# A change to a kernel

A Trainium2 kernel in raw Bass. Each change is traced through the code before it is run; then its result is given, and at the end why.

## The inputs

From the reference program:

~~~python
D_MODEL = 1024
BATCH = 1
SEQ = 256
DEPTH = 1
DEC_BATCH = 8
DEC_SEQ = 1
PAST_LEN = 2048
PAGE_SIZE = 128
N_MEM = 256
CHUNK = 128
A_GROUPS = 4
A_GROUP_DIM = 128
A_WIDTH = A_GROUPS * A_GROUP_DIM
B_PAIRS = ((128, 1), (512, 4), (2048, 16))
B_HEADS_PER_GROUP = 4
B_HEADS = B_HEADS_PER_GROUP * len(B_PAIRS)
B_HEAD_DIM = 64
B_WIDTH = B_HEADS * B_HEAD_DIM
B_OUT = B_HEADS_PER_GROUP * B_HEAD_DIM
BAND_BLOCK = 128
C_HEADS = 4
C_HEAD_DIM = 128
C_WIDTH = C_HEADS * C_HEAD_DIM
N_BRANCH = 3
REL_BUCKETS = 32
REL_MAX_DIST = 2048
N_EXPERTS = 32
TOP_K = 4
D_FF = D_MODEL
SWIGLU_LIMIT = 7.0
SWIGLU_ALPHA = 1.702
MOE_BLOCK = 128
EPS = 1e-6
NEG_INF = -1e30
IN_SPLITS = (B_WIDTH, 2 * B_WIDTH, 3 * B_WIDTH, 3 * B_WIDTH + A_WIDTH, 3 * B_WIDTH + 2 * A_WIDTH, 3 * B_WIDTH + 2 * A_WIDTH + C_WIDTH)
IN_WIDTH = 3 * B_WIDTH + 2 * A_WIDTH + C_WIDTH + N_BRANCH * D_MODEL
kernel_name = 'hybrid_gmlp_dilated_moe_step'
~~~

The reference program's inputs, by name, type and shape:

~~~text
x_prompt: float32 [1, 256, 1024]
x_sample: float32 [8, 1, 1024]
cache_win0_kv: float32 [1, 8, 128, 2, 4, 64]
cache_win1_kv: float32 [1, 8, 512, 2, 4, 64]
cache_win2_kv: float32 [1, 8, 2048, 2, 4, 64]
cache_mem_kv: float32 [1, 8, 256, 2, 4, 128]
mem_prompt: float32 [1, 256, 1024]
rel_bias: float32 [32, 12]
norm_mix: float32 [1, 1024]
norm_mem: float32 [1, 1024]
w_in: float32 [1, 1024, 6912]
ln_v_g: float32 [1, 512]
ln_v_b: float32 [1, 512]
w_spatial: float32 [1, 4, 128, 128]
b_spatial: float32 [1, 4, 128]
w_mem_kv: float32 [1, 1024, 1024]
w_branch_a: float32 [1, 512, 1024]
w_branch_b: float32 [1, 256, 1024]
w_branch_c: float32 [1, 512, 1024]
w_out: float32 [1, 1024, 1024]
norm_ffn: float32 [1, 1024]
w_router: float32 [1, 1024, 32]
b_router: float32 [1, 32]
w_gate_up: float32 [1, 32, 1024, 2048]
b_gate_up: float32 [1, 32, 2048]
w_down: float32 [1, 32, 1024, 1024]
b_down: float32 [1, 32, 1024]
norm_final: float32 [1024]
~~~

## The kernel

This version passes the check below. Parts that the changes do not touch are left out, as marked.

~~~python
import math
from contextlib import ExitStack
import concourse.bass as bass
import numpy as np
from concourse import mybir
F32 = mybir.dt.float32
F32R = mybir.dt.float32r
BF16 = mybir.dt.bfloat16
I32 = mybir.dt.int32
U32 = mybir.dt.uint32
ALU = mybir.AluOpType
ACT = mybir.ActivationFunctionType
AX = mybir.AxisListType
P = 128
D = 1024
KD = D // P
SEQ = 256
NS = 8
NT = SEQ + NS
TILES = ((0, 128), (128, 128), (256, NS))
PAIRS = ((128, 1), (512, 4), (2048, 16))
NG = len(PAIRS)
HPG = 4
NH = NG * HPG
HD = 64
BW = NH * HD
REL_BUCKETS = 32
REL_MAX_DIST = 2048
AG = 4
NM = 256
CH = 4
CD = 128
E = 32
TOPK = 4
EPS = 1e-6
NEG = -1e30
LIMIT = 7.0
ALPHA = 1.702
C_SCALE = 1.0 / math.sqrt(CD)
B_SCALE = 1.0 / math.sqrt(HD)
SLOTS = 64
PASSES = -(-NT // SLOTS)
CHUNKS = KD + KD // 2
RAW = 8
HALVES = 2 * KD
SPLIT = 4
PARTS = 3
HANK = 384
QO, KO, VO, UO, ZO, CO, GO = 0, BW, 2 * BW, 3 * BW, 3 * BW + 512, 3 * BW + 1024, 3 * BW + 1536
def t5_bucket(dist):
    dist = np.maximum(np.asarray(dist), 0)
    exact = REL_BUCKETS // 2
    ratio = np.log(np.maximum(dist, exact) / exact) / math.log(REL_MAX_DIST / exact)
    large = np.minimum(exact + (ratio * (REL_BUCKETS - exact)).astype(np.int32), REL_BUCKETS - 1)
    return np.where(dist < exact, dist, large).astype(np.int32)
# ... lines 56 to 76 left out
    def cols(w, a, b):
        return w[0, :, a:b].rearrange("(k p) c -> p k c", p=P)
    def whole(w, p):
        return w[0].rearrange("(k p) c -> p k c", p=p)
# ... lines 81 to 126 left out
ROTATING = {"vec", "wsp", "rel", "sbias", "memT", "kc", "xT", "vc", "kct", "q", "k", "v", "kt", "qc", "qs", "qcs", "vts",
            "selfb", "sk", "skc", "zv", "zu", "vat", "sp", "p", "g", "ssum", "sv", "wo", "hT", "rt", "pos"}
LAST_USE = {("kc", 3): 0, ("vc", 1): 1, ("q", 3): 2, ("k", 1): 3, ("k", 5): 4, ("v", 2, 0): 5, ("v", 2, 1): 6, ("qc", 3): 7,
# ... lines 130 to 136 left out
def here(nc):
    return nc.sbuf_base
def build(nc, I, C, O):
# ... lines 140 to 145 left out
    with ExitStack() as ctx:
        def sb(name, shape, dt=F32):
            return ctx.enter_context(nc.sbuf_tensor(name, shape, dt))
        def sem(name):
            return ctx.enter_context(nc.semaphore(name))
        scratch = sb("scratch", [P, 4 * 2048])
        split = nc.alloc_sbuf_tensor_at("split", [P, SPLIT, 2, D], F32R, offset=here(nc) - 4 * 2048 * 4)
        ring = sb("ring", [P, 8 * 2048])
        def block_view(name, p=P):
            n = block_at[name] % 4
            k = blocks[block_at[name]][1].shape[1]
            c = blocks[block_at[name]][1].shape[2]
            return ring[0:p, n * 4096:n * 4096 + k * c].rearrange("p (k c) -> p k c", k=k)
        def chunk_slot(k):
            return 2 + k % 4 if k < KD else (k - 2) % RAW
        def chunk_view(k):
            s = chunk_slot(k)
            return ring[:, s * 2048:(s + 1) * 2048]
        kv_b = [scratch[:, n * 1792:n * 1792 + 768].rearrange("p (g c) -> p g c", g=NG) for n in range(2)]
        kv_c = [scratch[:, n * 1792 + 768:(n + 1) * 1792].rearrange("p (t c) -> p t c", t=2) for n in range(2)]
        probs = [scratch[:, 3584 + n * 768:3584 + (n + 1) * 768] for n in range(2)]
        probs_t = [scratch[:, 5120 + n * 768:5120 + (n + 1) * 768] for n in range(2)]
# ... lines 168 to 171 left out
        merged_at = here(nc)
# ... lines 173 to 182 left out
        kc = sb("kc", [P, CH * NM + 2 * 1024])
# ... lines 184 to 187 left out
        bT_all = sb("bT", [P, HPG * NT])
# ... lines 189 to 192 left out
        ident, triu, before, flip, valid = (sq[:, 0:P], sq[:, P:2 * P], sq[:, 2 * P:3 * P], sq[:, 3 * P:4 * P],
                                            sq[:, 4 * P:4 * P + 3])
# ... lines 195 to 210 left out
        flat = merged[:, :, :].rearrange("p k t -> p (k t)")
# ... lines 212 to 226 left out
        br = sb("br", [P, E])
        flat_qk = qk[:, :, :].rearrange("p a b -> p (a b)")
        xr = flat_qk[:, 0:3 * D].rearrange("p (t c) -> p t c", t=3)
        h_low = flat_qk[0:SLOTS, 0:2 * D]
        gate = flat_qk[0:SLOTS, 2 * D:3 * D]
        xparts = kvt[:].bitcast(BF16).rearrange("p (a t c) -> p a t c", a=PARTS, t=3)
        brow = kc[0:E, 0:3 * D]
        up, sig, y_tok = (kc[0:SLOTS, n * D:(n + 1) * D] for n in range(3))
        bias = va[:, :, :].rearrange("p t c -> p (t c)").bitcast(BF16)
        gfin = qcT[:, :, :].rearrange("p a b -> p (a b)")[:, 0:D]
        gT = bT_all[0:SLOTS, 0:NT]
        sel_g = bT_all[:, 264:456].rearrange("p (t s) -> p t s", t=3)
        sel_p = bT_all[:, 456:552].bitcast(BF16).rearrange("p (t s) -> p t s", t=3)
        sel_b = bT_all[:, 552:616].bitcast(BF16)
        xg = wsp[:, :, :].rearrange("p a b -> p (a b)").rearrange("p (k s) -> p k s", k=KD)
        xsplit = nc.alloc_sbuf_tensor_at("xsplit", [P, KD, 2 * SLOTS], F32R, offset=merged_at)
        actT = flat[:, 1024:1536].rearrange("p (k s) -> p k s", k=KD)
        small = uT[:, :, :].rearrange("p a b -> p (a b)")
        lg = small[:, 0:96].rearrange("p (t e) -> p t e", t=3)
        mx8 = small[:, 96:120].rearrange("p (t e) -> p t e", t=3)
# ... lines 247 to 251 left out
        gw = small[:, 672:768].rearrange("p (t e) -> p t e", t=3)
        posm = small[:, 768:768 + 99].rearrange("p (t e) -> p t e", t=3)
# ... lines 254 to 257 left out
        psum = ctx.enter_context(nc.psum_tensor("psum", [P, 8 * 512], F32))
        bank = [psum[:, n * 512:(n + 1) * 512] for n in range(4)]
        wide = [psum[:, (4 + 2 * n) * 512:(6 + 2 * n) * 512] for n in range(2)]
        p_h, p_y, p_x, p_s = psum[:, 0:4 * 512], wide[0], wide[0][:, 0:512], (wide[1][:, 0:512], wide[1][:, 512:1024])
        rel_rows = nc.dram_tensor("rel_rows", [NG, HPG, HANK], F32)
        s_sq, s_vecr, s_wsp, s_rel, s_sels, s_lnw, s_bsp, s_w00 = (sem("in_" + n) for n in (
            "square", "vectors", "wsp", "rel", "sample", "lnw", "bsp", "w00"))
# ... lines 265 to 267 left out
        s_chunk_in = [sem(f"chunk_in{n}") for n in range(RAW)]
        s_down_used = sem("down_used")
# ... lines 270 to 277 left out
        s_kvout, s_kvcout, s_vaout = sem("out_kv"), sem("out_memkv"), sem("out_chunk_v")
# ... lines 279 to 282 left out
        s_tmax, s_texp = sem("top_shifted"), sem("top_exp")
        s_accout = sem("experts_summed")
        s_dve, s_act = sem("dve_step"), sem("act_step")
        s_p, s_pg, s_selb, s_gath, s_xf, s_xhi, s_xg, s_hi, s_lo, s_split_used, s_low, s_gate, s_sig, s_actv, s_aturn, s_actT, s_ytok, \
            s_gturn, s_gT, s_scat, s_acc, s_loop, s_y, s_upg = (sem("moe_" + n) for n in (
                "select", "gated_select", "bias_select", "gathered", "x_rows", "x_high", "x_split", "high", "low", "split_used",
                "h_low", "gate", "sigmoid", "act", "act_turned", "actT", "y_tok", "g_turned", "gT", "scattered", "added", "dve_step", "y", "up_times_gate"))
        s_bhi, s_bmid, s_bias, s_bres, s_parts, s_pstep = (sem("bias_" + n) for n in ("high", "mid", "done", "rest", "x_parts", "x_step"))
        s_iota = sem("iota")
        s_carry = sem("waits_carried")
        s_finj, s_fin, s_finT = sem("final_turned"), sem("final_rows"), sem("final_added")
        def taken(eng, *s):
            eng.wait_ge(s_taken[job[s] % 3], job[s] // 3 + 1)
        block = ctx.enter_context(nc.Block())
        @block.sync
        def _(sp):
# ... lines 299 to 308 left out
            def shift(g, bs):
                w = PAIRS[g][0]
                src = caches[g][0, bs, 1:w].rearrange("b w a h c -> b (w a h c)")
                dst = O[6 + g][0, bs, 0:w - 1].rearrange("b w a h c -> b (w a h c)")
                sp.dma_start(dst, src).then_inc(s_copy, 16)
# ... lines 314 to 328 left out
            def chunk(e, k):
                s = chunk_slot(k)
                if k < KD:
                    src = I["w_gate_up"][0, e, k * P:(k + 1) * P, :]
                    dst = chunk_view(k)
                else:
                    r = (k - KD) * 2 * P
                    src = I["w_down"][0, e, r:r + 2 * P, :].rearrange("(j p) c -> p j c", p=P)
                    dst = chunk_view(k).rearrange("p (j c) -> p j c", j=2)
                sp.dma_start(dst, src).then_inc(s_chunk_in[s], 16)
            def chunk_dyn(e, k):
                s = chunk_slot(k)
                if k < KD:
                    src = I["w_gate_up"][0, bass.ds(e, 1), k * P:(k + 1) * P, :].rearrange("e p c -> p (e c)")
                    dst = chunk_view(k)
                else:
                    r = (k - KD) * 2 * P
                    src = I["w_down"][0, bass.ds(e, 1), r:r + 2 * P, :].rearrange("e (j p) c -> p (e j) c", p=P)
                    dst = chunk_view(k).rearrange("p (j c) -> p j c", j=2)
                sp.dma_start(dst, src).then_inc(s_chunk_in[s], 16)
            ORDER = (0, 1, 2, 3, 4, 5, 8, 9, 10, 11, 6, 7)
            for k in ORDER:
                if k < KD and k >= 4:
                    sp.wait_ge(s_lo, 2 * (k - 3))
                else:
                    sp.wait_ge(s_job, last_job[{2: 17, 4: 18, 6: 19, 0: 20}[chunk_slot(k) // 2 * 2]])
                chunk(0, k)
            def one_expert(n32, e):
                for k in ORDER:
                    if k >= KD:
                        sp.wait_ge(s_down_used, n32 * 4 + (k - KD + 1 - 4))
                    elif k >= 4:
                        sp.wait_ge(s_lo, n32 * HALVES + 2 * (k - 3))
                    else:
                        sp.wait_ge(s_lo, n32 * HALVES + (2 * (k + 5) - HALVES))
                    chunk_dyn(e, k)
            with sp.Fori(1, E) as e:
                one_expert(e, e)
            sp.wait_ge(s_done["posm"], 1)
            flag = sp.value_load(over[0:1, 0:1], min_val=0, max_val=NT)
            with sp.If(flag > SLOTS):
# ... lines 370 to 390 left out
            def stream(n):
                b, a = n % NS, n // NS
                if n >= 2:
                    pool.wait_ge(s_kv_used, n - 1)
                for g, (w, dil) in enumerate(PAIRS):
                    src = caches[g][0, b, :, a].rearrange("(j r) h c -> j r (h c)", r=dil)[:, 0, :]
                    pool.dma_start(kv_b[n % 2][:, g, :], src).then_inc(s_kvin[n % 2], 16)
                src = I["cache_mem_kv"][0, b, :, a].rearrange("(t p) h c -> p t (h c)", p=P)
                pool.dma_start(kv_c[n % 2], src).then_inc(s_kvin[n % 2], 16)
# ... lines 400 to 425 left out
        def _(pe):
            def mm(out, lhsT, rhs, start=True, stop=True, **kw):
                return nc.tensor.matmul(out, lhsT, rhs, start=start, stop=stop, **kw)
            def turn(out, in_, n):
                return nc.tensor.transpose(out, in_, ident[0:n, 0:n])
            landed = set()
            def weights(name):
                n = block_at[name]
                if name not in landed:
                    pe.wait_ge(s_block_in[n % 4], 16 * (n // 4 + 1))
                    landed.add(name)
                return block_view(name, blocks[n][1].shape[0])
            def wide_tile(out, w, m, rhs, kn=KD):
                for k in range(kn):
                    last = mm(out, w[:, k, m * P:(m + 1) * P], rhs[:, k, :], k == 0, k == kn - 1)
                return last
            def row_tile(out, lhs, w, t, n):
                t0, tn = TILES[t]
                for k in range(KD):
                    last = mm(out[0:tn, 0:n], lhs[:, k, t0:t0 + tn], w[:, k, 0:n], k == 0, k == KD - 1)
                return last
            pe.wait_ge(s_sq, 16)
            pe.wait_ge(s_done["ones"], 2)
            for s in steps:
# ... lines 450 to 624 left out
                elif kind == "hT":
                    k, = a
                    pe.wait_ge(s_done["xr"], 1)
                    for t, (t0, tn) in enumerate(TILES):
                        last = turn(o[:, t0:t0 + tn], xr[0:tn, t, k * P:(k + 1) * P], tn)
# ... lines 630 to 641 left out
                    last.then_inc(s_job, 1)
            for n in range(len(job) - 3, len(job)):
                pe.wait_ge(s_taken[n % 3], n // 3 + 1)
            def gather(count):
                pe.wait_ge(s_p, count)
                for k in range(KD):
                    for i in range(3 * PARTS):
                        t, tn = i // PARTS, TILES[i // PARTS][1]
                        last = mm(p_x[:, k * SLOTS:(k + 1) * SLOTS], xparts[0:tn, i % PARTS, t, k * P:(k + 1) * P], sel_p[0:tn, t, :],
                                  i == 0, i == 3 * PARTS - 1)
                last.then_inc(s_gath, 1)
            def scatter(n33, c):
                if c >= 2:
                    pe.wait_ge(s_acc, n33 * KD + (c - 1))
                mm(p_s[c % 2][:, 0:NT], y_tok[:, c * P:(c + 1) * P], gT).then_inc(s_scat, 1)
            def one_pass(b):
                gather(b * (E + 1) + 1)
                with pe.Fori(0, E) as i:
                    n33 = b * (E + 1) + i
                    n32 = b * E + i
                    for q in range(HALVES):
                        k, half = q // 2, q % 2
                        ho = p_h[:, half * D:(half + 1) * D]
                        if q == 0:
                            pe.wait_ge(s_xg, n33 + 1)
                        if q == 1:
                            pe.wait_ge(s_ytok, n33 + 1)
                            pe.wait_ge(s_gT, n33 + 1)
                        if 1 <= q <= KD:
                            scatter(n33, q - 1)
                        if q == KD + 4:
                            pe.wait_ge(s_acc, n33 * KD + KD)
                            pe.wait_ge(s_pg, n32 + 1)
                            pe.sem_inc(s_carry, 1)
                            for t, (t0, tn) in enumerate(TILES):
                                last = turn(p_s[1][0:SLOTS, t0:t0 + tn], sel_g[0:tn, t, :], tn)
                            last.then_inc(s_gturn, 1)
                        pe.wait_ge(s_lo, n32 * HALVES + (q + 1))
                        for part in range(2):
                            for n in range(2):
                                cs = slice(n * 512, (n + 1) * 512)
                                last = mm(ho[:, cs], xsplit[:, k, :], split[:, q % SPLIT, part, cs], k == 0 and part == 0,
                                          k == KD - 1 and part == 1, skip_group_check=True)
                        last.then_inc(s_split_used, 1)
                        if q == HALVES // 2:
                            pe.wait_ge(s_selb, n32 + 1)
                            for n in range(4):
                                mm(p_h[:, n * 512:(n + 1) * 512], sel_b[0:PARTS * E, :], bias[0:PARTS * E, n * 512:(n + 1) * 512], False, False,
                                   skip_group_check=True)
                    gather(n33 + 2)
                    pe.wait_ge(s_actv, n32 + 1)
                    pe.sem_inc(s_carry, 1)
                    for k in range(KD):
                        last = turn(p_s[0][:, k * SLOTS:(k + 1) * SLOTS], gate[:, k * P:(k + 1) * P], SLOTS)
                    last.then_inc(s_aturn, 1)
                    pe.wait_ge(s_actT, n32 + 1)
                    pe.wait_ge(s_xf, n33 + 2)
                    for k in range(KD):
                        c = KD + k // 2
                        if k % 2 == 0:
                            pe.wait_ge(s_chunk_in[chunk_slot(c)], n32 * 16 + 16)
                        w = chunk_view(c).rearrange("p (j c) -> p j c", j=2)[:, k % 2, :]
                        for n in range(2):
                            cs = slice(n * 512, (n + 1) * 512)
                            last = mm(p_y[0:SLOTS, cs], actT[:, k, :], w[:, cs], k == 0, k == KD - 1, skip_group_check=True)
                        if k == 0:
                            for n in range(2):
                                cs = slice(n * 512, (n + 1) * 512)
                                mm(p_y[0:SLOTS, cs], sel_b[0:PARTS * E, 0:SLOTS], bias[0:PARTS * E, 2 * D + n * 512:2 * D + (n + 1) * 512],
                                   False, False, skip_group_check=True)
                        if k % 2:
                            last.then_inc(s_down_used, 1)
                    pe.wait_ge(s_down_used, n32 * 4 + 4)
                    pe.sem_inc(s_y, 1)
                last33 = b * (E + 1) + E
                pe.wait_ge(s_ytok, last33 + 1)
                pe.wait_ge(s_gT, last33 + 1)
                for c in range(KD):
                    scatter(last33, c)
# ... lines 721 to 734 left out
        def _(dve):
            done = [0]
            def seq(ins):
                done[0] += 1
                ins.then_inc(s_dve, 1)
                dve.wait_ge(s_dve, done[0])
            def rms_scale(r, n, count):
                dve.wait_ge(s_ss, count)
                nc.vector.tensor_scalar(r, r, 1.0 / n, EPS, ALU.mult, ALU.add).then_inc(s_ms, 1)
            V = nc.vector
# ... lines 745 to 763 left out
            for s in steps:
# ... lines 765 to 769 left out
                    def ready(n=n):
                        dve.wait_ge(s_job, n + 1)
                    def own(n=n):
                        dve.wait_ge(s_taken[n % 3], n // 3 + 1)
# ... lines 774 to 952 left out
                elif kind == "g":
# ... lines 954 to 960 left out
                    if br_ == "a":
                        if m == 0:
                            taken(dve, "kct", 1)
                        V.tensor_scalar(merged[:, m, :], tmp[i % 2], 0.5, None, ALU.mult).then_inc(s_done["merged"], 1)
                    else:
                        seq(V.scalar_tensor_tensor(merged[:, m, :], tmp[i % 2], 0.5, merged[:, m, :], ALU.mult, ALU.add))
                        dve.sem_inc(s_done["merged"], 1)
                elif kind == "wo":
# ... lines 969 to 972 left out
                    xs = x1[0:tn, t, n2 * 512:(n2 + 1) * 512]
                    V.tensor_tensor(xs, xs, o[0:tn, :], ALU.add).then_inc(free, 1)
                elif kind == "norm_f":
                    rms_scale(stat[:, 24:27], D, 8)
                    dve.wait_ge(s_rt, 4)
                    seq(V.reciprocal(stat[:, 24:27], stat[:, 24:27]))
                    for t, (_, tn) in enumerate(TILES):
                        seq(V.tensor_scalar(xr[0:tn, t, :], x1[0:tn, t, :], stat[0:tn, 24 + t:25 + t], None, ALU.mult))
                    dve.sem_inc(s_done["xr"], 1)
                    seq(V.memset(small[:, 0:880], 0.0))
                    seq(V.memset(sel_b, 0.0))
                elif kind == "bias":
                    dve.wait_ge(s_bhi, 1)
                    V.tensor_tensor(brow, brow, bias[0:E, :], ALU.subtract).then_inc(s_bres, 1)
                    dve.wait_ge(s_bmid, 2)
                    V.tensor_tensor(bias[2 * E:3 * E, :], brow, flat_qk.bitcast(BF16)[0:E, 0:3 * D], ALU.subtract).then_inc(s_bias, 1)
                elif kind == "hT":
                    k, = a
                    ready()
                    V.tensor_scalar(merged[:, k, :], o[:, 0:NT], g_ffn[:, k:k + 1], None, ALU.mult).then_inc(free, 1)
                elif kind == "rt":
                    t, = a
# ... lines 995 to 999 left out
                elif kind == "top":
# ... lines 1001 to 1003 left out
                    seq(V.tensor_copy(idf, idx[:]))
                    V.tensor_tensor(gk, mx8[:, :, 0:TOPK], mx8[:, :, 0:1].to_broadcast([P, 3, TOPK]), ALU.subtract).then_inc(s_tmax, 1)
                    dve.wait_ge(s_texp, 1)
                    seq(V.tensor_reduce(gsum, gk, AX.X, ALU.add))
# ... lines 1008 to 1017 left out
                elif kind == "pos":
                    ready()
                    seq(V.memset(posm, -1.0))
                    seq(V.scalar_tensor_tensor(posm[:, :, 0:E], o[:, 0:3 * E].rearrange("p (t e) -> p t e", t=3), 1.0, msk, ALU.add, ALU.mult))
                    seq(V.tensor_scalar(posm[:, :, 0:E], posm[:, :, 0:E], -1.0, None, ALU.add))
                    seq(V.tensor_reduce(most, o[0:1, 3 * E:4 * E], AX.X, ALU.max))
                    V.tensor_copy(over[:], most).then_inc(free, 1)
                    own()
                    dve.sem_inc(s_done["posm"], 1)
# ... lines 1027 to 1029 left out
            for n in range(2):
                dve.wait_ge(s_pstep, n + 1)
                for t, (_, tn) in enumerate(TILES):
                    ins = V.tensor_tensor(xr[0:tn, t, :], xr[0:tn, t, :], xparts[0:tn, n, t, :], ALU.subtract)
                    done[0] += 1
                    ins.then_inc(s_dve, 1)
                dve.wait_ge(s_dve, done[0])
                dve.sem_inc(s_parts, 1)
            dve.wait_ge(s_pstep, 3)
            STEPS = 3
            def select_p(b, e):
                first = iota[:, b * SLOTS:(b + 1) * SLOTS] if isinstance(b, int) else iota[:, bass.ds(b * SLOTS, SLOTS)]
                place = posm[:, :, e:e + 1] if isinstance(e, int) else posm[:, :, bass.ds(e, 1)]
                V.tensor_tensor(sel_p, first.unsqueeze(1).to_broadcast([P, 3, SLOTS]), place.to_broadcast([P, 3, SLOTS]),
                                ALU.is_equal).then_inc(s_p, 1)
            def take_x(n33):
                dve.wait_ge(s_gath, n33 + 1)
                V.tensor_tensor(xg, p_x.rearrange("p (k s) -> p k s", k=KD), g_ffn.unsqueeze(2).to_broadcast([P, KD, SLOTS]),
                                ALU.mult).then_inc(s_xf, 1)
            def split_x(n33):
                dve.wait_ge(s_xhi, n33 + 1)
                V.tensor_tensor(xsplit[:, :, SLOTS:2 * SLOTS], xg, xsplit[:, :, 0:SLOTS].bitcast(F32), ALU.subtract).then_inc(s_xg, 1)
            def add_up(n33, c):
                dve.wait_ge(s_scat, n33 * KD + (c + 1))
                V.tensor_tensor(acc[:, c, :], p_s[c % 2][:, 0:NT], acc[:, c, :], ALU.add).then_inc(s_acc, 1)
            def one_pass(b):
                select_p(b, 0)
                V.memset(gT, 0.0).then_inc(s_gT, 1)
                take_x(b * (E + 1))
                dve.wait_ge(s_xf, b * (E + 1) + 1)
                V.memset(p_y[0:SLOTS, :], 0.0).then_inc(s_y, 1)
                split_x(b * (E + 1))
                with dve.Fori(0, E) as i:
                    n33 = b * (E + 1) + i
                    n32 = b * E + i
                    step = [0]
                    def link(ins):
                        step[0] += 1
                        ins.then_inc(s_loop, 1)
                        dve.wait_ge(s_loop, n32 * STEPS + step[0])
                    for q in range(HALVES):
                        w = chunk_view(q // 2)[:, (q % 2) * D:(q % 2 + 1) * D]
                        dve.wait_ge(s_hi, n32 * HALVES + (q + 1))
                        V.tensor_tensor(split[:, q % SPLIT, 1, :], w, split[:, q % SPLIT, 0, :].bitcast(F32), ALU.subtract).then_inc(s_lo, 1)
                        if q == 3:
                            dve.wait_ge(s_p, n33 + 1)
                            V.tensor_tensor(sel_g, sel_p, gw[:, :, bass.ds(i, 1)].to_broadcast([P, 3, SLOTS]), ALU.mult).then_inc(s_pg, 1)
                            dve.wait_ge(s_y, n33 + 1)
                            V.tensor_copy(sel_b[0:PARTS * E, 0:SLOTS],
                                          expert_row[:, bass.ds(i, 1)].to_broadcast([PARTS * E, SLOTS])).then_inc(s_selb, 1)
                            dve.wait_ge(s_pg, n32 + 1)
                            select_p(b, i + 1)
                        if 5 <= q < 5 + KD:
                            add_up(n33, q - 5)
                    dve.wait_ge(s_low, n32 * 2 + 1)
                    link(V.tensor_tensor(gate, p_h[0:SLOTS, 0:D], h_low[:, 0:D], ALU.add))
                    V.tensor_scalar(gate, gate, LIMIT, None, ALU.min).then_inc(s_gate, 1)
                    dve.wait_ge(s_low, n32 * 2 + 2)
                    link(V.tensor_tensor(up, p_h[0:SLOTS, D:2 * D], h_low[:, D:2 * D], ALU.add))
                    link(V.tensor_scalar(up, up, LIMIT, -LIMIT, ALU.min, ALU.max))
                    dve.wait_ge(s_gate, n32 + 1)
                    V.scalar_tensor_tensor(up, up, 1.0, gate, ALU.add, ALU.mult).then_inc(s_upg, 1)
                    take_x(n33 + 1)
                    dve.wait_ge(s_upg, n32 + 1)
                    dve.wait_ge(s_sig, n32 + 1)
                    V.tensor_tensor(gate, up, sig, ALU.mult).then_inc(s_actv, 1)
                    split_x(n33 + 1)
                    assert step[0] == STEPS
                for c in range(KD):
                    add_up(b * (E + 1) + E, c)
                dve.wait_ge(s_acc, b * ((E + 1) * KD) + (E + 1) * KD)
            one_pass(0)
            flag = dve.value_load(over[0:1, 0:1], min_val=0, max_val=NT)
# ... lines 1103 to 1106 left out
            for t, (_, tn) in enumerate(TILES):
                dve.wait_ge(s_finj, t + 1)
                V.tensor_tensor(x1[0:tn, t, :], x1[0:tn, t, :], wide[t % 2][0:tn, :], ALU.add).then_inc(s_finT, 1)
            rms_scale(stat[:, 28:31], D, 11)
            dve.wait_ge(s_rt, 5)
# ... lines 1112 to 1117 left out
        def _(act):
            A = nc.scalar
            done = [0]
            def seq(ins):
                done[0] += 1
                ins.then_inc(s_act, 1)
                act.wait_ge(s_act, done[0])
# ... lines 1125 to 1139 left out
            def squares(dst, src, junk):
                A.activation(junk, src, ACT.Square, accum_out=dst).then_inc(s_ss, 1)
# ... lines 1142 to 1154 left out
            for s in steps:
# ... lines 1156 to 1160 left out
                    def take(out, in_, name, n=n, free=free):
                        act.wait_ge(s_job, n + 1)
                        A.copy(out, in_).then_inc(free, 1)
# ... lines 1164 to 1227 left out
                elif kind == "bias":
                    act.wait_ge(s_brow_in, 32)
                    act.wait_ge(s_vaout, 16)
                    mid = flat_qk.bitcast(BF16)[0:E, 0:3 * D]
                    A.copy(bias[0:E, :], brow).then_inc(s_bhi, 1)
                    act.wait_ge(s_bres, 1)
                    A.copy(mid, brow).then_inc(s_bmid, 1)
                    A.copy(bias[E:2 * E, :], brow).then_inc(s_bmid, 1)
                elif kind == "top":
                    act.wait_ge(s_tmax, 1)
                    A.activation(gk, gk, ACT.Exp).then_inc(s_texp, 1)
            act.wait_ge(s_kvout, 16 * 12)
            for n in range(PARTS):
                if n == 0:
                    act.wait_ge(s_done["xr"], 1)
                else:
                    act.wait_ge(s_parts, n)
                if n == 1:
                    taken(act, "hT", KD - 1)
                for t, (_, tn) in enumerate(TILES):
                    ins = A.copy(xparts[0:tn, n, t, :], xr[0:tn, t, :])
                ins.then_inc(s_pstep, 1)
            def high_x(n33):
                act.wait_ge(s_xf, n33 + 1)
                A.copy(xsplit[:, :, 0:SLOTS], xg).then_inc(s_xhi, 1)
            def take_y(n33):
                act.wait_ge(s_y, n33 + 1)
                A.copy(y_tok, p_y[0:SLOTS, :]).then_inc(s_ytok, 1)
            def one_pass(b):
                high_x(b * (E + 1))
                with act.Fori(0, E) as i:
                    n33 = b * (E + 1) + i
                    n32 = b * E + i
                    for q in range(HALVES):
                        k = q // 2
                        w = chunk_view(k)[:, (q % 2) * D:(q % 2 + 1) * D]
                        if q % 2 == 0:
                            act.wait_ge(s_chunk_in[chunk_slot(k)], n32 * 32 + 16 * (k // 4 + 1))
                        if q >= SPLIT:
                            act.wait_ge(s_split_used, n32 * HALVES + (q - SPLIT + 1))
                        A.copy(split[:, q % SPLIT, 0, :], w).then_inc(s_hi, 1)
                        if q == SPLIT - 1:
                            take_y(n33)
                    act.wait_ge(s_split_used, n32 * HALVES + (HALVES - 1))
                    A.copy(h_low[:, 0:D], p_h[SLOTS:2 * SLOTS, 0:D]).then_inc(s_low, 1)
                    act.wait_ge(s_split_used, n32 * HALVES + HALVES)
                    A.copy(h_low[:, D:2 * D], p_h[SLOTS:2 * SLOTS, D:2 * D]).then_inc(s_low, 1)
                    act.wait_ge(s_gate, n32 + 1)
                    A.activation(sig, gate, ACT.Sigmoid, scale=ALPHA).then_inc(s_sig, 1)
                    act.wait_ge(s_gturn, n32 + 1)
                    A.copy(gT, p_s[1][0:SLOTS, 0:NT]).then_inc(s_gT, 1)
                    high_x(n33 + 1)
                    act.wait_ge(s_aturn, n32 + 1)
                    A.copy(actT, p_s[0].rearrange("p (k s) -> p k s", k=KD)).then_inc(s_actT, 1)
                take_y(b * (E + 1) + E)
            one_pass(0)
            flag = act.value_load(over[0:1, 0:1], min_val=0, max_val=NT)
# ... lines 1285 to 1292 left out
_INS = ["x_prompt", "x_sample", "cache_win0_kv", "cache_win1_kv", "cache_win2_kv", "cache_mem_kv", "mem_prompt", "rel_bias", "norm_mix",
        "norm_mem", "w_in", "ln_v_g", "ln_v_b", "w_spatial", "b_spatial", "w_mem_kv", "w_branch_a", "w_branch_b", "w_branch_c", "w_out",
        "norm_ffn", "w_router", "b_router", "w_gate_up", "b_gate_up", "w_down", "b_down", "norm_final"]
_OUTS = [(1, SEQ, D), (NS, 1, D), (1, 1, 128, 2, HPG, HD), (1, 1, 256, 2, HPG, HD), (1, 1, 256, 2, HPG, HD), (1, 1, NM, 2, CH, CD),
         (1, NS, 128, 2, HPG, HD), (1, NS, 512, 2, HPG, HD), (1, NS, 2048, 2, HPG, HD), (1, NS, 1, AG, 128)]
def kernel(**inputs):
# ... lines 1299 to 1301 left out
    arrays, ins, consts = {}, {}, {}
    for name in _INS:
        a = np.ascontiguousarray(inputs[name])
        arrays[f"in_{name}"] = a
        ins[name] = nc.dram_tensor(f"in_{name}", a.shape, mybir.dt.from_np(a.dtype), kind="ExternalInput").ap()
    for name, a in shape_constants().items():
        arrays[f"const_{name}"] = a
        consts[name] = nc.dram_tensor(f"const_{name}", a.shape, F32, kind="ExternalInput").ap()
    outs = [nc.dram_tensor(f"out_{i}", shape, F32, kind="ExternalOutput").ap() for i, shape in enumerate(_OUTS)]
# ... lines 1311 to 1314 left out
~~~

## The check

Each version is built for the chip and then run in the instruction-level simulator with its race detector on. The run must end, and the outputs must be finite and agree with the reference within bounds. A version can fail by a data race, a semaphore race, a deadlock, NaN or inf, wrong values, a read of memory that it has not written, or a refusal by the build. The simulator fills memory that was never written with NaN and refuses most reads of bytes that still belong to an earlier tile. The race detector takes semaphore waits and drains, with what follows from them, as order. Queue order serves between TensorE's matmuls and transposes, except in the row-tile case below; on another engine it does not order a compute instruction's write after an earlier compute instruction's read, whatever the distance. It also counts as data races, when nothing orders them, two engines on one PSUM bank and 32-partition quadrant, reads included; two matmuls from different row tiles of one tiling mode into one bank and quadrant; and two Pool instructions in which different Q7 cores both read or both write the same 16 partitions, the cores being counted from each operand's start partition. A wait on an engine's compute instruction covers its earlier compute instructions. Most reads of SBUF or PSUM bytes last written under another tensor's name are refused, padding included.

## Change 1, to the kernel above

~~~diff
--- before.py
+++ after.py
@@ -44,6 +44,9 @@
 RAW = 8
 HALVES = 2 * KD
 SPLIT = 4
+DOWN = 4
+NATIVE = KD - DOWN
+SPLITS = HALVES + DOWN
 PARTS = 3
 HANK = 384
 QO, KO, VO, UO, ZO, CO, GO = 0, BW, 2 * BW, 3 * BW, 3 * BW + 512, 3 * BW + 1024, 3 * BW + 1536
@@ -161,6 +164,8 @@
         def chunk_view(k):
             s = chunk_slot(k)
             return ring[:, s * 2048:(s + 1) * 2048]
+        def split_source(q):
+            return chunk_view(q // 2)[:, (q % 2) * D:(q % 2 + 1) * D]
         kv_b = [scratch[:, n * 1792:n * 1792 + 768].rearrange("p (g c) -> p g c", g=NG) for n in range(2)]
         kv_c = [scratch[:, n * 1792 + 768:(n + 1) * 1792].rearrange("p (t c) -> p t c", t=2) for n in range(2)]
         probs = [scratch[:, 3584 + n * 768:3584 + (n + 1) * 768] for n in range(2)]
@@ -227,20 +232,20 @@
         br = sb("br", [P, E])
         flat_qk = qk[:, :, :].rearrange("p a b -> p (a b)")
         xr = flat_qk[:, 0:3 * D].rearrange("p (t c) -> p t c", t=3)
-        h_low = flat_qk[0:SLOTS, 0:2 * D]
-        gate = flat_qk[0:SLOTS, 2 * D:3 * D]
+        h_tok = flat_qk[:, 0:2 * D]
         xparts = kvt[:].bitcast(BF16).rearrange("p (a t c) -> p a t c", a=PARTS, t=3)
         brow = kc[0:E, 0:3 * D]
-        up, sig, y_tok = (kc[0:SLOTS, n * D:(n + 1) * D] for n in range(3))
+        gate, up, th_g, actT = (kc[:, n * 512:(n + 1) * 512].rearrange("p (k s) -> p k s", k=KD) for n in range(4))
+        y_tok = kc[:, 2 * D:3 * D]
         bias = va[:, :, :].rearrange("p t c -> p (t c)").bitcast(BF16)
         gfin = qcT[:, :, :].rearrange("p a b -> p (a b)")[:, 0:D]
-        gT = bT_all[0:SLOTS, 0:NT]
-        sel_g = bT_all[:, 264:456].rearrange("p (t s) -> p t s", t=3)
-        sel_p = bT_all[:, 456:552].bitcast(BF16).rearrange("p (t s) -> p t s", t=3)
-        sel_b = bT_all[:, 552:616].bitcast(BF16)
+        gT = bT_all[:, 0:NT]
+        sel_g = bT_all[:, 264:648].rearrange("p (t s) -> p t s", t=3)
+        sel_p = bT_all[:, 648:744].bitcast(BF16).rearrange("p (t s) -> p t s", t=3)
+        sel_b = bT_all[:, 744:808].bitcast(BF16)
         xg = wsp[:, :, :].rearrange("p a b -> p (a b)").rearrange("p (k s) -> p k s", k=KD)
         xsplit = nc.alloc_sbuf_tensor_at("xsplit", [P, KD, 2 * SLOTS], F32R, offset=merged_at)
-        actT = flat[:, 1024:1536].rearrange("p (k s) -> p k s", k=KD)
+        asplit = nc.alloc_sbuf_tensor_at("asplit", [P, KD, 2 * SLOTS], F32R, offset=merged_at + 4 * KD * 2 * SLOTS)
         small = uT[:, :, :].rearrange("p a b -> p (a b)")
         lg = small[:, 0:96].rearrange("p (t e) -> p t e", t=3)
         mx8 = small[:, 96:120].rearrange("p (t e) -> p t e", t=3)
@@ -258,7 +263,9 @@
         psum = ctx.enter_context(nc.psum_tensor("psum", [P, 8 * 512], F32))
         bank = [psum[:, n * 512:(n + 1) * 512] for n in range(4)]
         wide = [psum[:, (4 + 2 * n) * 512:(6 + 2 * n) * 512] for n in range(2)]
-        p_h, p_y, p_x, p_s = psum[:, 0:4 * 512], wide[0], wide[0][:, 0:512], (wide[1][:, 0:512], wide[1][:, 512:1024])
+        p_h, p_y, p_s = psum[:, 0:4 * 512], wide[0], (wide[1][:, 0:512], wide[1][:, 512:1024])
+        p_x = p_s[0]
+        p_hT = p_h.rearrange("p (a k s) -> p a k s", a=2, k=KD)
         rel_rows = nc.dram_tensor("rel_rows", [NG, HPG, HANK], F32)
         s_sq, s_vecr, s_wsp, s_rel, s_sels, s_lnw, s_bsp, s_w00 = (sem("in_" + n) for n in (
             "square", "vectors", "wsp", "rel", "sample", "lnw", "bsp", "w00"))
@@ -283,10 +290,10 @@
         s_tmax, s_texp = sem("top_shifted"), sem("top_exp")
         s_accout = sem("experts_summed")
         s_dve, s_act = sem("dve_step"), sem("act_step")
-        s_p, s_pg, s_selb, s_gath, s_xf, s_xhi, s_xg, s_hi, s_lo, s_split_used, s_low, s_gate, s_sig, s_actv, s_aturn, s_actT, s_ytok, \
+        s_p, s_pg, s_selb, s_gath, s_xf, s_xhi, s_xg, s_hi, s_lo, s_split_used, s_h, s_hturn, s_low, s_gate, s_th, s_actv, s_ahi, s_asplit, s_ytok, \
             s_gturn, s_gT, s_scat, s_acc, s_loop, s_y, s_upg = (sem("moe_" + n) for n in (
                 "select", "gated_select", "bias_select", "gathered", "x_rows", "x_high", "x_split", "high", "low", "split_used",
-                "h_low", "gate", "sigmoid", "act", "act_turned", "actT", "y_tok", "g_turned", "gT", "scattered", "added", "dve_step", "y", "up_times_gate"))
+                "h", "h_turned", "low_turned", "gate", "tanh", "act", "act_high", "act_split", "y_tok", "g_turned", "gT", "scattered", "added", "dve_step", "y", "up_times_gate"))
         s_bhi, s_bmid, s_bias, s_bres, s_parts, s_pstep = (sem("bias_" + n) for n in ("high", "mid", "done", "rest", "x_parts", "x_step"))
         s_iota = sem("iota")
         s_carry = sem("waits_carried")
@@ -346,21 +353,22 @@
                     src = I["w_down"][0, bass.ds(e, 1), r:r + 2 * P, :].rearrange("e (j p) c -> p (e j) c", p=P)
                     dst = chunk_view(k).rearrange("p (j c) -> p j c", j=2)
                 sp.dma_start(dst, src).then_inc(s_chunk_in[s], 16)
-            ORDER = (0, 1, 2, 3, 4, 5, 8, 9, 10, 11, 6, 7)
-            for k in ORDER:
+            for k in range(CHUNKS):
                 if k < KD and k >= 4:
                     sp.wait_ge(s_lo, 2 * (k - 3))
                 else:
                     sp.wait_ge(s_job, last_job[{2: 17, 4: 18, 6: 19, 0: 20}[chunk_slot(k) // 2 * 2]])
                 chunk(0, k)
             def one_expert(n32, e):
-                for k in ORDER:
-                    if k >= KD:
-                        sp.wait_ge(s_down_used, n32 * 4 + (k - KD + 1 - 4))
+                for k in range(CHUNKS):
+                    if k >= KD + DOWN // 2:
+                        sp.wait_ge(s_down_used, n32 * NATIVE + (2 * (k - KD + 1) - DOWN - NATIVE))
+                    elif k >= KD:
+                        sp.wait_ge(s_lo, n32 * SPLITS + (2 * (k + 1) - SPLITS))
                     elif k >= 4:
-                        sp.wait_ge(s_lo, n32 * HALVES + 2 * (k - 3))
+                        sp.wait_ge(s_lo, n32 * SPLITS + 2 * (k - 3))
                     else:
-                        sp.wait_ge(s_lo, n32 * HALVES + (2 * (k + 5) - HALVES))
+                        sp.wait_ge(s_lo, n32 * SPLITS + (2 * (k + 5) - SPLITS))
                     chunk_dyn(e, k)
             with sp.Fori(1, E) as e:
                 one_expert(e, e)
@@ -645,16 +653,19 @@
             def gather(count):
                 pe.wait_ge(s_p, count)
                 for k in range(KD):
-                    for i in range(3 * PARTS):
-                        t, tn = i // PARTS, TILES[i // PARTS][1]
-                        last = mm(p_x[:, k * SLOTS:(k + 1) * SLOTS], xparts[0:tn, i % PARTS, t, k * P:(k + 1) * P], sel_p[0:tn, t, :],
-                                  i == 0, i == 3 * PARTS - 1)
+                    ks, out = slice(k * P, (k + 1) * P), p_x[:, k * SLOTS:(k + 1) * SLOTS]
+                    for t in range(2):
+                        for n in range(PARTS):
+                            mm(out, xparts[:, n, t, ks], sel_p[:, t, :], t + n == 0, False)
+                    last = mm(out, xparts[0:PARTS * E, 0, 2, ks], sel_p[0:PARTS * E, 2, :], False, True)
                 last.then_inc(s_gath, 1)
             def scatter(n33, c):
                 if c >= 2:
                     pe.wait_ge(s_acc, n33 * KD + (c - 1))
                 mm(p_s[c % 2][:, 0:NT], y_tok[:, c * P:(c + 1) * P], gT).then_inc(s_scat, 1)
             def one_pass(b):
+                if not isinstance(b, int):
+                    pe.wait_ge(s_acc, b * ((E + 1) * KD))
                 gather(b * (E + 1) + 1)
                 with pe.Fori(0, E) as i:
                     n33 = b * (E + 1) + i
@@ -674,9 +685,9 @@
                             pe.wait_ge(s_pg, n32 + 1)
                             pe.sem_inc(s_carry, 1)
                             for t, (t0, tn) in enumerate(TILES):
-                                last = turn(p_s[1][0:SLOTS, t0:t0 + tn], sel_g[0:tn, t, :], tn)
+                                last = turn(p_s[1][:, t0:t0 + tn], sel_g[0:tn, t, :], tn)
                             last.then_inc(s_gturn, 1)
-                        pe.wait_ge(s_lo, n32 * HALVES + (q + 1))
+                        pe.wait_ge(s_lo, n32 * SPLITS + (q + 1))
                         for part in range(2):
                             for n in range(2):
                                 cs = slice(n * 512, (n + 1) * 512)
@@ -688,30 +699,40 @@
                             for n in range(4):
                                 mm(p_h[:, n * 512:(n + 1) * 512], sel_b[0:PARTS * E, :], bias[0:PARTS * E, n * 512:(n + 1) * 512], False, False,
                                    skip_group_check=True)
+                    for half in range(2):
+                        pe.wait_ge(s_h, n32 * 2 + (half + 1))
+                        pe.sem_inc(s_carry, 1)
+                        for k in range(KD):
+                            f = half * D + k * P
+                            last = turn(p_hT[:, half, k, :], h_tok[:, f:f + P], P)
+                        last.then_inc(s_hturn, 1)
                     gather(n33 + 2)
                     pe.wait_ge(s_actv, n32 + 1)
-                    pe.sem_inc(s_carry, 1)
-                    for k in range(KD):
-                        last = turn(p_s[0][:, k * SLOTS:(k + 1) * SLOTS], gate[:, k * P:(k + 1) * P], SLOTS)
-                    last.then_inc(s_aturn, 1)
-                    pe.wait_ge(s_actT, n32 + 1)
-                    pe.wait_ge(s_xf, n33 + 2)
-                    for k in range(KD):
+                    for n in range(2):
+                        mm(p_y[:, n * 512:(n + 1) * 512], sel_b[0:PARTS * E, :], bias[0:PARTS * E, 2 * D + n * 512:2 * D + (n + 1) * 512],
+                           True, False, skip_group_check=True)
+                    order = [DOWN] + list(range(DOWN)) + list(range(DOWN + 1, KD))
+                    for k in order:
                         c = KD + k // 2
-                        if k % 2 == 0:
-                            pe.wait_ge(s_chunk_in[chunk_slot(c)], n32 * 16 + 16)
-                        w = chunk_view(c).rearrange("p (j c) -> p j c", j=2)[:, k % 2, :]
-                        for n in range(2):
-                            cs = slice(n * 512, (n + 1) * 512)
-                            last = mm(p_y[0:SLOTS, cs], actT[:, k, :], w[:, cs], k == 0, k == KD - 1, skip_group_check=True)
-                        if k == 0:
+                        if k >= DOWN:
+                            if k % 2 == 0:
+                                pe.wait_ge(s_chunk_in[chunk_slot(c)], n32 * 16 + 16)
+                            w = chunk_view(c).rearrange("p (j c) -> p j c", j=2)[:, k % 2, :]
                             for n in range(2):
                                 cs = slice(n * 512, (n + 1) * 512)
-                                mm(p_y[0:SLOTS, cs], sel_b[0:PARTS * E, 0:SLOTS], bias[0:PARTS * E, 2 * D + n * 512:2 * D + (n + 1) * 512],
-                                   False, False, skip_group_check=True)
-                        if k % 2:
+                                last = mm(p_y[0:SLOTS, cs], actT[:, k, :], w[:, cs], False, k == KD - 1, skip_group_check=True)
                             last.then_inc(s_down_used, 1)
-                    pe.wait_ge(s_down_used, n32 * 4 + 4)
+                        else:
+                            q = HALVES + k
+                            if k == 0:
+                                pe.wait_ge(s_asplit, n32 + 1)
+                            pe.wait_ge(s_lo, n32 * SPLITS + (q + 1))
+                            for part in range(2):
+                                for n in range(2):
+                                    cs = slice(n * 512, (n + 1) * 512)
+                                    last = mm(p_y[:, cs], asplit[:, k, :], split[:, q % SPLIT, part, cs], False, False, skip_group_check=True)
+                            last.then_inc(s_split_used, 1)
+                    pe.wait_ge(s_down_used, n32 * NATIVE + NATIVE)
                     pe.sem_inc(s_y, 1)
                 last33 = b * (E + 1) + E
                 pe.wait_ge(s_ytok, last33 + 1)
@@ -976,6 +997,8 @@
                     rms_scale(stat[:, 24:27], D, 8)
                     dve.wait_ge(s_rt, 4)
                     seq(V.reciprocal(stat[:, 24:27], stat[:, 24:27]))
+                    dve.wait_ge(s_kvout, 16 * 12)
+                    seq(V.memset(xparts[0:PARTS * E, 0, 2, :], 0.0))
                     for t, (_, tn) in enumerate(TILES):
                         seq(V.tensor_scalar(xr[0:tn, t, :], x1[0:tn, t, :], stat[0:tn, 24 + t:25 + t], None, ALU.mult))
                     dve.sem_inc(s_done["xr"], 1)
@@ -1020,6 +1043,8 @@
                     seq(V.memset(posm, -1.0))
                     seq(V.scalar_tensor_tensor(posm[:, :, 0:E], o[:, 0:3 * E].rearrange("p (t e) -> p t e", t=3), 1.0, msk, ALU.add, ALU.mult))
                     seq(V.tensor_scalar(posm[:, :, 0:E], posm[:, :, 0:E], -1.0, None, ALU.add))
+                    for n in range(1, PARTS):
+                        seq(V.tensor_copy(posm[n * E:n * E + NS, 2, :], posm[0:NS, 2, :]))
                     seq(V.tensor_reduce(most, o[0:1, 3 * E:4 * E], AX.X, ALU.max))
                     V.tensor_copy(over[:], most).then_inc(free, 1)
                     own()
@@ -1057,7 +1082,7 @@
                 V.memset(gT, 0.0).then_inc(s_gT, 1)
                 take_x(b * (E + 1))
                 dve.wait_ge(s_xf, b * (E + 1) + 1)
-                V.memset(p_y[0:SLOTS, :], 0.0).then_inc(s_y, 1)
+                V.memset(p_y, 0.0).then_inc(s_y, 1)
                 split_x(b * (E + 1))
                 with dve.Fori(0, E) as i:
                     n33 = b * (E + 1) + i
@@ -1067,13 +1092,15 @@
                         step[0] += 1
                         ins.then_inc(s_loop, 1)
                         dve.wait_ge(s_loop, n32 * STEPS + step[0])
-                    for q in range(HALVES):
-                        w = chunk_view(q // 2)[:, (q % 2) * D:(q % 2 + 1) * D]
-                        dve.wait_ge(s_hi, n32 * HALVES + (q + 1))
+                    def low(q, w):
+                        dve.wait_ge(s_hi, n32 * SPLITS + (q + 1))
                         V.tensor_tensor(split[:, q % SPLIT, 1, :], w, split[:, q % SPLIT, 0, :].bitcast(F32), ALU.subtract).then_inc(s_lo, 1)
+                    for q in range(SPLITS - 1):
+                        low(q, split_source(q))
                         if q == 3:
                             dve.wait_ge(s_p, n33 + 1)
-                            V.tensor_tensor(sel_g, sel_p, gw[:, :, bass.ds(i, 1)].to_broadcast([P, 3, SLOTS]), ALU.mult).then_inc(s_pg, 1)
+                            V.tensor_tensor(sel_g.rearrange("p t (a s) -> p t a s", a=2), sel_p.unsqueeze(2).to_broadcast([P, 3, 2, SLOTS]),
+                                            gw[:, :, bass.ds(i, 1)].unsqueeze(3).to_broadcast([P, 3, 2, SLOTS]), ALU.mult).then_inc(s_pg, 1)
                             dve.wait_ge(s_y, n33 + 1)
                             V.tensor_copy(sel_b[0:PARTS * E, 0:SLOTS],
                                           expert_row[:, bass.ds(i, 1)].to_broadcast([PARTS * E, SLOTS])).then_inc(s_selb, 1)
@@ -1081,18 +1108,22 @@
                             select_p(b, i + 1)
                         if 5 <= q < 5 + KD:
                             add_up(n33, q - 5)
+                    hi, lo = slice(0, SLOTS), slice(SLOTS, 2 * SLOTS)
                     dve.wait_ge(s_low, n32 * 2 + 1)
-                    link(V.tensor_tensor(gate, p_h[0:SLOTS, 0:D], h_low[:, 0:D], ALU.add))
-                    V.tensor_scalar(gate, gate, LIMIT, None, ALU.min).then_inc(s_gate, 1)
+                    link(V.tensor_tensor(gate, p_hT[:, 0, :, hi], gate, ALU.add))
+                    V.tensor_scalar(gate, gate, LIMIT, 0.5, ALU.min, ALU.mult).then_inc(s_gate, 1)
                     dve.wait_ge(s_low, n32 * 2 + 2)
-                    link(V.tensor_tensor(up, p_h[0:SLOTS, D:2 * D], h_low[:, D:2 * D], ALU.add))
+                    link(V.tensor_tensor(up, p_hT[:, 1, :, hi], up, ALU.add))
                     link(V.tensor_scalar(up, up, LIMIT, -LIMIT, ALU.min, ALU.max))
                     dve.wait_ge(s_gate, n32 + 1)
                     V.scalar_tensor_tensor(up, up, 1.0, gate, ALU.add, ALU.mult).then_inc(s_upg, 1)
+                    dve.wait_ge(s_upg, n32 + 1)
+                    dve.wait_ge(s_th, n32 + 1)
+                    V.scalar_tensor_tensor(actT, th_g, 1.0, up, ALU.add, ALU.mult).then_inc(s_actv, 1)
+                    dve.wait_ge(s_ahi, n32 + 1)
+                    V.tensor_tensor(asplit[:, :, lo], actT, asplit[:, :, hi].bitcast(F32), ALU.subtract).then_inc(s_asplit, 1)
+                    low(SPLITS - 1, split_source(SPLITS - 1))
                     take_x(n33 + 1)
-                    dve.wait_ge(s_upg, n32 + 1)
-                    dve.wait_ge(s_sig, n32 + 1)
-                    V.tensor_tensor(gate, up, sig, ALU.mult).then_inc(s_actv, 1)
                     split_x(n33 + 1)
                     assert step[0] == STEPS
                 for c in range(KD):
@@ -1246,39 +1277,46 @@
                     taken(act, "hT", KD - 1)
                 for t, (_, tn) in enumerate(TILES):
                     ins = A.copy(xparts[0:tn, n, t, :], xr[0:tn, t, :])
+                if n > 0:
+                    ins = A.copy(xparts[n * E:n * E + NS, 0, 2, :], xr[0:NS, 2, :])
                 ins.then_inc(s_pstep, 1)
             def high_x(n33):
                 act.wait_ge(s_xf, n33 + 1)
                 A.copy(xsplit[:, :, 0:SLOTS], xg).then_inc(s_xhi, 1)
             def take_y(n33):
                 act.wait_ge(s_y, n33 + 1)
-                A.copy(y_tok, p_y[0:SLOTS, :]).then_inc(s_ytok, 1)
+                A.copy(y_tok, p_y).then_inc(s_ytok, 1)
             def one_pass(b):
                 high_x(b * (E + 1))
                 with act.Fori(0, E) as i:
                     n33 = b * (E + 1) + i
                     n32 = b * E + i
-                    for q in range(HALVES):
-                        k = q // 2
-                        w = chunk_view(k)[:, (q % 2) * D:(q % 2 + 1) * D]
+                    def high(q):
                         if q % 2 == 0:
-                            act.wait_ge(s_chunk_in[chunk_slot(k)], n32 * 32 + 16 * (k // 4 + 1))
+                            k = q // 2
+                            act.wait_ge(s_chunk_in[chunk_slot(k)], n32 * 32 + 16 * (k // 4 + 1) if k < KD else n32 * 16 + 16)
                         if q >= SPLIT:
-                            act.wait_ge(s_split_used, n32 * HALVES + (q - SPLIT + 1))
-                        A.copy(split[:, q % SPLIT, 0, :], w).then_inc(s_hi, 1)
+                            act.wait_ge(s_split_used, n32 * SPLITS + (q - SPLIT + 1))
+                        A.copy(split[:, q % SPLIT, 0, :], split_source(q)).then_inc(s_hi, 1)
+                    for q in range(SPLITS - 1):
+                        high(q)
                         if q == SPLIT - 1:
                             take_y(n33)
-                    act.wait_ge(s_split_used, n32 * HALVES + (HALVES - 1))
-                    A.copy(h_low[:, 0:D], p_h[SLOTS:2 * SLOTS, 0:D]).then_inc(s_low, 1)
-                    act.wait_ge(s_split_used, n32 * HALVES + HALVES)
-                    A.copy(h_low[:, D:2 * D], p_h[SLOTS:2 * SLOTS, D:2 * D]).then_inc(s_low, 1)
+                    for half in range(2):
+                        act.wait_ge(s_split_used, n32 * SPLITS + (HALVES - 1 + half))
+                        A.copy(h_tok[:, half * D:(half + 1) * D], p_h[:, half * D:(half + 1) * D]).then_inc(s_h, 1)
+                    act.wait_ge(s_hturn, n32 * 2 + 1)
+                    A.copy(gate, p_hT[:, 0, :, SLOTS:2 * SLOTS]).then_inc(s_low, 1)
+                    act.wait_ge(s_hturn, n32 * 2 + 2)
+                    A.copy(up, p_hT[:, 1, :, SLOTS:2 * SLOTS]).then_inc(s_low, 1)
                     act.wait_ge(s_gate, n32 + 1)
-                    A.activation(sig, gate, ACT.Sigmoid, scale=ALPHA).then_inc(s_sig, 1)
+                    A.activation(th_g, gate, ACT.Tanh, scale=ALPHA).then_inc(s_th, 1)
                     act.wait_ge(s_gturn, n32 + 1)
-                    A.copy(gT, p_s[1][0:SLOTS, 0:NT]).then_inc(s_gT, 1)
+                    A.copy(gT, p_s[1][:, 0:NT]).then_inc(s_gT, 1)
+                    act.wait_ge(s_actv, n32 + 1)
+                    A.copy(asplit[:, :, 0:SLOTS], actT).then_inc(s_ahi, 1)
+                    high(SPLITS - 1)
                     high_x(n33 + 1)
-                    act.wait_ge(s_aturn, n32 + 1)
-                    A.copy(actT, p_s[0].rearrange("p (k s) -> p k s", k=KD)).then_inc(s_actT, 1)
                 take_y(b * (E + 1) + E)
             one_pass(0)
             flag = act.value_load(over[0:1, 0:1], min_val=0, max_val=NT)
~~~

### Trace

1. The diff, hunk by hunk.
   - Constants: `DOWN = 4`, `NATIVE = 4`, `SPLITS = 20`. `split_source(q)` reads half of chunk `q // 2`.
   - Overlays: `h_tok`; `gate`/`up`/`th_g`/`actT`/`y_tok` in `kc`; `gT`, `sel_g`, `sel_p`, `sel_b` in `bT_all`; `asplit` behind `xsplit`.
   - PSUM: `p_x` moves to `p_s[0]` (bank 6); `p_hT` views banks 0-3.
   - Semaphores: `s_h`, `s_hturn`, `s_th`, `s_ahi`, `s_asplit` are new.
   - SP: chunk order becomes 0..11, with new reuse waits.
   - PE: `gather` packs tile 2 into K=96; h is turned; four down blocks use the split ring, four are native.
   - DVE: `xparts` memset, `posm` copies, full `p_y` memset, duplicated `sel_g`, new activation chain.
   - ACT: `xparts` copies, `high(q)`, h copies, Tanh, `asplit` high part.

2. Extents. `kc` is 1024 + 2048 = 3072 columns: four of 512, then `y_tok` at 2048:3072. `bT_all` has 4*264 = 1056: `sel_g` 264:648, `sel_p` 648:744, `sel_b` 744:808. `asplit` spans bytes 4096 to 8192 from `merged_at`; `merged` is 8*264*4 = 8448. These fit. Other views of `flat` may be in left-out lines.

3. Is the K=96 gather fully written? `V.memset(xparts[0:PARTS * E, 0, 2, :], 0.0)` precedes `s_done["xr"]`, on which ACT waits before copying part 0. ACT then writes partitions 32:40 and 64:72 from `xr`, and `posm` is copied to the same partitions. The remaining rows multiply zero. The sum of three parts is preserved. The memset waits `s_kvout` 192, the wait ACT had for those bytes; its DMA issue lines are left out.

4. Is the arithmetic still right? The gate becomes min(g, 7)/2, Tanh has scale ALPHA, so th = tanh(ALPHA*g/2). `up` becomes (u+1)*g/2, and `actT` = (th+1)*that, equal to (u+1)*g*sigmoid(ALPHA*g). `y_tok` has high rows 0:64 and low rows 64:128, and `gT` repeats the gate weights on both halves, so scatter sums them. `sel_b` columns 64:128 are zero, so bias enters once.

5. PSUM banks. Can ACT copy half 1 (banks 2-3) while PE turns half 0 (banks 0-1)? Those banks differ; turn half 1 waits the second `s_h`. DVE's read of half 0 follows `s_low` 1, ACT's read of the same banks. The next expert's q=0 matmul follows PE's `s_actv` wait, which covers DVE's reads.

6. Bank 6 now holds gather and even scatters. Gather inside the loop follows `pe.wait_ge(s_acc, n33 * KD + KD)`. Next scatter 0 at q=1 follows `s_xg`, after `take_x`. After the last trip, does `scatter(last33, 0)` follow the last `take_x`? ACT's `high_x(n33+1)` waits `s_xf`, then `take_y` raises `s_ytok`, on which PE waits. That orders it.

7. Ring of chunks, expert 1. Chunk 0 waits `s_lo` 20-10 = 10 (q=8, 9 of expert 0, slot 2's chunk 4). Chunk 3 waits 16. Chunk 8 waits 18 (q=16, 17), chunk 9 waits 20. Chunk 10 waits `s_down_used` 2 (k=4, 5), chunk 11 waits 4. Slots 6 and 7 get 16 per expert, matching `n32 * 16 + 16`. No cycle: h needs only q up to 15, and highs 16 to 18 need `s_split_used` 13 to 15.

8. The `split` ring has four slots, `q % SPLIT`. Within expert 0, high 16 waits 13 (q=12 used), high 18 waits 15, high 19 waits 16. Low follows its high. What protects slots 0-3 at the start of expert 1? They now hold q=16..19 of expert 0, read by PE in `mm(p_y[:, cs], asplit[:, k, :], split[:, q % SPLIT, part, cs], ...)`.

9. In expert 1, `if q >= SPLIT:` skips the wait for q=0..3. Formerly ACT had already waited `n32 * HALVES + HALVES`, the full 16, before its second h copy, so every slot was free. Now the highest `s_split_used` wait in trip 0 is 16 of 20, in the h copy and `high(19)`. Values 17 to 20 are not awaited there.

10. Does another wait cover it? After `high(19)`, ACT waits `s_xf` 2. That comes from DVE `take_x(1)`, which waits `s_gath` 2; PE issues that gather before the bias matmul and all down matmuls. DVE before it waits `s_ahi` and `s_hi` 20, both ACT's. So `s_xf` carries no completion of q=16..19.

11. ACT's remaining wait before `high(0)` of trip 1 is `s_chunk_in` of slot 2, value 48. That DMA was issued after SP saw `s_lo` 10. SP's earlier waits on its queue concern expert 0's loads and no `s_split_used` or current `s_down_used`. In a general trip i+1, SP's preceding chunks 10 and 11 waited on downs of expert i-1, one expert too old. `take_y`, whose `s_y` would cover the down matmuls, stands after q=3's copy.

12. Thus ACT's `A.copy(split[:, 0, 0, :], ...)` in trip 1 writes bytes PE reads at q=16 of trip 0, with no order between them; slots 1, 2 and 3 likewise. DVE's `low(0)` waits only for `s_hi` 21, so it writes the low half equally early, its `s_y` wait coming after low 3. The Trainium skill's overview page says engines are independent and unsynchronized access to shared memory is a real hazard.

13. Remaining places. `asplit` and `actT` are rewritten only after DVE's `s_y` wait at q=3, covering PE's reads; ACT's write follows through `s_actv`. `p_y`'s start matmul follows `s_ytok`. `sel_g` uses three free dimensions, within the 3-D pattern the Trainium skill gives for tensor_tensor. `s_down_used` makes 4 per expert, matching NATIVE.

14. Weighing: steps 2 to 7 and 13 turn up no fault in the printed lines. The unguarded wrap of the split ring occurs at every expert boundary within a pass, beginning between experts 0 and 1, and rests on no unseen line. The forecast is a data race between PE's reads of `split` and ACT's (then DVE's) next writes.

Verdict before the run: it fails with a data race (chance of passing: 5 in 100).

### Result

The version failed with a data race.

~~~text
RaceCondition: Single-core race (core 0)
WRITE(split_49) without proper synchronization with prior op READ(split_49) which is PE instruction #1343, but this WRITE is only synchronized with PE instructions through #1338.
Prior Instruction I-2359 :  PE Matmult wait:S[moe_low]>=R[PE_tmp_2356] out=[dt.float32@psum_set+2048:[[4096, 128], [1, 512]]] in=[dt.float32r@split_49_set:[[8192, 128], [1, 512]], dt.float32r@asplit_51_set:[[1024, 128], [1, 128]]] start_tensor_calc=False stop_tensor_calc=False tile_size=(128, 128) tile_position=(0, 0) 
Current Instruction I-4501 : ACT TensorCopy wait:S[chunk_in2]>=R[Activation_tmp_4498] out=[dt.float32r@split_49_set:[[8192, 128], [1, 1024]]] in=[dt.float32@ring_set+4096:[[16384, 128], [1, 1024]]]  update:S[moe_high]++1
~~~

## Trying a fix

Steps 8 to 12 found this fault: ACT's write I-4501, gated by `chunk_in2`, is synchronized with PE through #1338, not with I-2359 (#1343), which reads `split_49` beside `asplit_51`. Copies 0 to 3 need all 20 earlier `s_split_used` counts; ACT is the place, as DVE follows through `s_hi`.

~~~diff
--- before.py
+++ after.py
@@ -1296,6 +1296,5 @@
                             k = q // 2
                             act.wait_ge(s_chunk_in[chunk_slot(k)], n32 * 32 + 16 * (k // 4 + 1) if k < KD else n32 * 16 + 16)
-                        if q >= SPLIT:
-                            act.wait_ge(s_split_used, n32 * SPLITS + (q - SPLIT + 1))
+                        act.wait_ge(s_split_used, n32 * SPLITS + max(q - SPLIT + 1, 0))
                         A.copy(split[:, q % SPLIT, 0, :], split_source(q)).then_inc(s_hi, 1)
                     for q in range(SPLITS - 1):
~~~

Copies 0 to 3 now wait for `n32 * SPLITS`: zero in the first trip, then every earlier reader of the ring. No cycle appears: PE reaches 20 with `s_asplit` and `s_lo` 20, whose producers precede ACT's new wait, and chunks 10 and 11 do not need the next trip. Later `s_split_used` increments follow the wait through `s_hi` and `s_lo`. The remaining risk is a race or a wrong value that the first error hid. Chance of passing: 87 in 100.

The patched version passed the check.

The run confirms that the printed order is enough for the check; the patched version was not run on a chip. The patch cures the fault but adds more order than needed. "Copies 0 to 3 need all 20" is false: copies 0, 1, 2 and 3 need 17, 18, 19 and 20. Waiting for 20 at copy 0 gives up the overlap of copies 0 to 2 with the last down blocks that use the split ring.

## Why change 1 failed

The rule is that a slot may be rewritten only when the write is ordered after its last reader, here by a wait of its own or through other waits, and that a skipped first wait is safe only while such order covers the previous trip's last uses. It follows from engines being independent, as the Trainium skill's overview says, so a chip can overwrite an operand still being read (not run). Before the change, `act.wait_ge(s_split_used, n32 * HALVES + HALVES)`, ahead of the second h copy, had already awaited every use.

The trace in hindsight. Steps 8 to 11 decided it and hold: the skipped waits, the largest wait of 16 of 20, and `s_xf` resting on a gather issued too early. Recounted: 10, 18 and 20 for `s_lo`, 48 for slot 2, 2 and 4 for `s_down_used`, 13 to 16 for the highs, 21 for `s_hi`. Step 2's doubt about other views of `flat` and step 3's `s_kvout` issues rest on left-out lines; the patched version keeps both and passes the check. Step 13's `sel_g` pattern also survives there. Step 12's DVE write and slots 1 to 3 are not named by the message; they follow from the same code.

To carry over. When a loop gains uses of a ring at its end, recount the last wait of the trip against the new total, and find what orders the next trip's first, unguarded writes after those added reads.
